# A change to a kernel

A Trainium2 kernel in raw Bass. Each change is traced through the code before it is run; then its result is given, and at the end why.

## The inputs

From the reference program:

~~~python
D_MODEL = 1024
BATCH = 1
SEQ = 128
DEPTH = 1
DEC_BATCH = 1
DEC_SEQ = 1024
PAST_LEN = 256
GRID_W = 64
MIX_WIDTH = D_MODEL
HG_WIDTH = MIX_WIDTH // 2
HG_HEAD_DIM = 128
HG_HEADS = HG_WIDTH // HG_HEAD_DIM
ATT_WIDTH = MIX_WIDTH - HG_WIDTH
HEAD_DIM = 64
N_HEADS = ATT_WIDTH // HEAD_DIM
N_KV_HEADS = 2
KV_WIDTH = N_KV_HEADS * HEAD_DIM
IN_WIDTH = 5 * HG_WIDTH + ATT_WIDTH + 2 * KV_WIDTH
D_FF = 128 * ((8 * D_MODEL // 3 + 127) // 128)
CHUNK = 16
Q_BLOCK = 128
ROPE_THETA = 10000.0
N_MOD = 9
ALPHA = (2.0 * DEPTH) ** 0.25
BETA = (8.0 * DEPTH) ** -0.25
LN_EPS = 1e-6
RMS_EPS = 1e-6
f32 = jnp.float32
kernel_name = "hymba_hgrn2_gqa_macaron_deepnorm_prefix_dit_step"
_drawn_inputs = setup_inputs
def setup_inputs(seed: int = 0) -> dict:
    key = jax.random.key(seed)
    ks = jax.random.split(key, 24)
    nrm = lambda k, shape, scale: scale * jax.random.normal(k, shape, f32)
    d = D_MODEL
    col_scale = jnp.ones((IN_WIDTH,), f32)
    col_scale = col_scale.at[HG_WIDTH:2 * HG_WIDTH].set(BETA).at[IN_WIDTH - KV_WIDTH:].set(BETA)
    return {
        "x_prompt": nrm(ks[0], (BATCH, SEQ, d), 1.0),
        "x_sample": nrm(ks[1], (DEC_BATCH, DEC_SEQ, d), 1.0),
        "cache_k": nrm(ks[2], (DEC_BATCH, DEPTH, PAST_LEN, N_KV_HEADS, HEAD_DIM), 1.0),
        "cache_v": nrm(ks[3], (DEC_BATCH, DEPTH, PAST_LEN, N_KV_HEADS, HEAD_DIM), 0.5),
        "state_hgrn_fwd": nrm(ks[4], (DEC_BATCH, DEPTH, HG_HEADS, HG_HEAD_DIM, HG_HEAD_DIM), 0.5),
        "state_hgrn_bwd": nrm(ks[5], (DEC_BATCH, DEPTH, HG_HEADS, HG_HEAD_DIM, HG_HEAD_DIM), 0.5),
        "c": nrm(ks[6], (DEC_BATCH, d), 1.0),
        "c_ctx": nrm(ks[7], (d,), 1.0),
        "w_mod": nrm(ks[8], (DEPTH, d, N_MOD * d), 0.5 * d ** -0.5),
        "b_mod": nrm(ks[9], (DEPTH, N_MOD * d), 0.02),
        "w_ffn1_in": nrm(ks[10], (DEPTH, d, 2 * D_FF), BETA * d ** -0.5),
        "w_ffn1_out": nrm(ks[11], (DEPTH, D_FF, d), BETA * D_FF ** -0.5),
        "w_ffn2_in": nrm(ks[12], (DEPTH, d, 2 * D_FF), BETA * d ** -0.5),
        "w_ffn2_out": nrm(ks[13], (DEPTH, D_FF, d), BETA * D_FF ** -0.5),
        "w_in": nrm(ks[14], (DEPTH, d, IN_WIDTH), d ** -0.5) * col_scale,
        "w_out": nrm(ks[15], (DEPTH, MIX_WIDTH, d), BETA * MIX_WIDTH ** -0.5),
        "q_norm_g": 1.0 + nrm(ks[16], (DEPTH, HEAD_DIM), 0.05),
        "k_norm_g": 1.0 + nrm(ks[17], (DEPTH, HEAD_DIM), 0.05),
        "hg_norm_g": 1.0 + nrm(ks[18], (DEPTH, HG_WIDTH), 0.05),
        "lb_logits_fwd": nrm(ks[19], (DEPTH + 1, HG_WIDTH), 0.5),
        "lb_logits_bwd": nrm(ks[20], (DEPTH + 1, HG_WIDTH), 0.5),
        "ln_g": 1.0 + nrm(ks[21], (DEPTH, 3, d), 0.05),
        "ln_b": nrm(ks[22], (DEPTH, 3, d), 0.02),
    }
def setup_inputs(seed=0):
    import zlib
    import numpy as np
    out = dict(_drawn_inputs(seed))
    spreads = {}
    factors = {'cache_k': 8.0,
     'cache_v': 8.0,
     'state_hgrn_fwd': 8.0,
     'state_hgrn_bwd': 8.0,
     'w_ffn1_in': 3.286,
     'w_ffn1_out': 3.288,
     'w_ffn2_in': 3.384,
     'w_ffn2_out': 3.376,
     'q_norm_g': 8.0,
     'hg_norm_g': 8.0}
    for name, (base, spread) in spreads.items():
        noise = np.random.default_rng([zlib.crc32(name.encode()), seed]).standard_normal(out[name].shape)
        drawn = base * np.exp(spread * noise) if base else spread * noise
        out[name] = __import__('jax').numpy.asarray(drawn.astype(out[name].dtype))
    for name, factor in factors.items():
        out[name] = (out[name] * factor).astype(out[name].dtype)
    return out
~~~

## The kernel

This version passes the check below. Parts that the changes do not touch are left out, as marked.

~~~python
from contextlib import ExitStack
import numpy as np
import concourse.bass as bass
from concourse import mybir
ALU = mybir.AluOpType
ACT = mybir.ActivationFunctionType
F32 = mybir.dt.float32
F16 = mybir.dt.float16
F32R = mybir.dt.float32r
I32 = mybir.dt.int32
AX_X = mybir.AxisListType.X
P = 128
# ... lines 13 to 16 left out
NT = TOK // P
CTX_T = N_LAT // P
# ... lines 19 to 26 left out
HGH = 4
NH, NKV, DH = 8, 2, 64
QW, KVW = NH * DH, NKV * DH
# ... lines 30 to 42 left out
PASSES = ((0, 0), (0, 1), (1, 0))
# ... lines 44 to 55 left out
        self.eng, self.sem, self.n = eng, sem, 0
# ... lines 57 to 61 left out
    def begin(self, i, per, before=0):
# ... lines 63 to 76 left out
    return nc.vector.tensor_reduce(out, x, AX_X, ALU.max, apply_absolute_value=True)
class Feed:
    def __init__(self, K, ctx, nc, tag, src, tmp, banks, scale_i, shift_i):
        self.K, self.nc, self.src, self.tmp, self.banks = K, nc, src, tmp, banks
        self.scale_i, self.shift_i = scale_i, shift_i
        sem = lambda n: K.semaphore(f"{tag}_{n}")
        self.turned, self.affine, self.hi, self.lo = sem("turned"), sem("affine"), sem("feed_hi"), sem("feed_lo")
# ... lines 84 to 92 left out
    def turn(self, pe, wait_chunk):
        for c in range(NCH):
            wait_chunk(c)
            for k in range(KT):
                self.turn_piece(pe, c, k)
    def scale(self, act, chunks=range(NCH)):
        K, nc, nb = self.K, self.nc, len(self.banks)
# ... lines 100 to 114 left out
        K, nc = self.K, self.nc
# ... lines 116 to 122 left out
        self.K, self.nc, self.ln_i, self.gate_i = K, nc, ln_i, gate_i
        self.res_src, self.out_dst, self.gB, self.bB, self.xo = res_src, out_dst, gB, bB, xo
        sem = lambda n: K.semaphore(f"{tag}_{n}")
# ... lines 126 to 136 left out
        K = self.K
# ... lines 138 to 175 left out
    def unit(self, dve, t, Y):
        dve.wait_ge(self.bn, t + 1)
        dve.wait_ge(self.rstd, t + 1)
        nc = self.nc
        nc.vector.tensor_scalar(Y[:, t, :], Y[:, t, :], self.mv[:, t, 0:1], self.rs[:, t:t + 1],
                                ALU.subtract, ALU.mult).then_inc(self.z, 1)
        if t == 0:
            dve.wait_ge(self.rows, 32)
        else:
            dve.wait_ge(self.stored, 16 * t)
        dve.wait_ge(self.z, t + 1)
        self.link(nc.vector.tensor_tensor(self.xo, Y[:, t, :], self.gB, ALU.mult))
        nc.vector.tensor_tensor(self.xo, self.xo, self.bB, ALU.add).then_inc(self.xo_done, 1)
# ... lines 189 to 198 left out
class Modulation:
# ... lines 200 to 203 left out
    def __init__(self, K, nc, place, banks):
        self.K, self.nc = K, nc
        sem = lambda n: K.semaphore(f"mod_{n}")
# ... lines 207 to 230 left out
        K, rows1, rows2 = self.K, self.rows1, self.rows2
        turned = lambda a: a.rearrange("(j p) -> j p", p=P)
# ... lines 233 to 269 left out
        nc, K = self.nc, self.K
# ... lines 271 to 281 left out
        nc, K = self.nc, self.K
# ... lines 283 to 323 left out
        K = self.K
# ... lines 325 to 337 left out
        nc, K = self.nc, self.K
# ... lines 339 to 342 left out
        for i, c0 in enumerate((C_LBF, C_LBB)):
# ... lines 344 to 348 left out
        nc, K, link, bounds = self.nc, self.K, self.link, self.bounds
# ... lines 350 to 361 left out
    def step(self, dve, n):
        nc = self.nc
        g, s = n // self.STEPS, n % self.STEPS
        k, v = s // 2, s % 2
        load = 4 * g + k // 2
        w = self.ring[load % 4][:, k % 2, :]
        acc, factor = self.acc[:, v, :], self.silu[:, k, v:v + 1]
        if v == 0 and k % 2 == 0:
            dve.wait_ge(self.w_in[load % 4], 16 * (load // 4 + 3))
        if s == 0:
            if g:
                dve.wait_ge(self.summed, g)
            if self.ORDER[g] in self.ROWS:
                dve.wait_ge(self.base_in, 16 * (self.ROWS.index(self.ORDER[g]) + 1))
        if s >= 2:
            dve.wait_ge(self.stepped, n - 1)
            ins = nc.vector.scalar_tensor_tensor(acc, w, factor, acc, ALU.mult, ALU.add)
        elif self.ORDER[g] in self.ROWS:
            ins = nc.vector.scalar_tensor_tensor(acc, w, factor, self.base[:], ALU.mult, ALU.add)
        else:
            ins = nc.vector.tensor_scalar(acc, w, factor, None, ALU.mult)
        ins.then_inc(self.stepped, 1)
    def late_columns(self, dve):
        nc, K, M, link, bounds, ncol = self.nc, self.K, self.K.mod, self.link, self.bounds, self.ncol
# ... lines 386 to 411 left out
        nc, K, link, bounds = self.nc, self.K, self.link, self.bounds
# ... lines 413 to 419 left out
def ffn_phase(nc, K, place, banks, tag, w_in, w_out, res_src, out_dst, gate_i, ln_i, feed_i, unit_i, first=False):
    with ExitStack() as ctx:
        sem = lambda n: K.semaphore(f"{tag}_{n}")
        Y = K.Y
# ... lines 424 to 446 left out
        pa, pu, py = banks[0:2], banks[2:4], banks[4:7]
# ... lines 448 to 457 left out
        block = ctx.enter_context(nc.Block())
# ... lines 459 to 715 left out
        def _(dve):
# ... lines 717 to 776 left out
            def add(i, t, fresh=False):
                for half in range(2):
# ... lines 779 to 783 left out
                    else:
                        ins = nc.vector.scalar_tensor_tensor(dst, py[m % 3], hq[:], dst, ALU.mult, ALU.add)
# ... lines 786 to 900 left out
        def _(gp):
            if mod:
                mod.constants(gp)
            norm.pool(gp)
def qkv_phase(nc, K, place, banks):
    NH10 = NH + NKV
    with ExitStack() as ctx:
        sem = lambda n: K.semaphore(f"qkv_{n}")
# ... lines 909 to 922 left out
        hi, lo, acc, left = sem("w_hi"), sem("w_lo"), sem("accumulated"), sem("left_psum")
# ... lines 924 to 927 left out
        block = ctx.enter_context(nc.Block())
        @block.sync
        def _(sp):
            def load(m):
                col = pieces[m]
                sp.dma_start(wraw[m % 2][:], wv[:, :, col:col + W]).then_inc(raw_in[m % 2], 16)
            load(0)
            load(1)
            sp.dma_start(g[:, 0, :], K.q_g.broadcast_to([P, DH])).then_inc(consts, 16)
            sp.dma_start(g[:, 1, :], K.k_g.broadcast_to([P, DH])).then_inc(consts, 16)
            for i in range(2):
                sp.dma_start(tab[:, i], K.rope[i].rearrange("(t p) d -> p t d", p=P)).then_inc(consts, 16)
            sp.wait_ge(lo, 1)
            load(2)
            sp.wait_ge(left, 3 * NT)
            sp.dma_start(K.new_v, K.V[:, CTX_T, :]).then_inc(cached, 16)
            sp.wait_ge(roped, NT)
            sp.dma_start(K.new_k, K.QK[:, CTX_T, QW:]).then_inc(cached, 16)
            sp.wait_ge(cached, 32)
        @block.tensor
        def _(pe):
# ... lines 949 to 970 left out
        def _(act):
            for m in range(len(pieces)):
# ... lines 973 to 975 left out
                nc.scalar.activation(w[m % 2][0][:], wraw[m % 2][:], ACT.Copy, scale=ws[:, m:m + 1]).then_inc(hi, 1)
                if m >= 1:
                    for t in range(NT):
                        u = (m - 1) * NT + t
                        act.wait_ge(acc, u + 1)
                        nc.scalar.activation(K.QK[:, t, (m - 1) * W:m * W], banks[u % 4][:, 0:W], ACT.Copy,
                                             scale=winv[:, m - 1:m]).then_inc(left, 1)
            m = NP - 1
            for t in range(NT + 1):
                if t < NT:
# ... lines 986 to 988 left out
                    nc.scalar.activation(K.V[:, t, :], banks[u % 4][:, KVW:W], ACT.Copy, scale=winv[:, m:m + 1]).then_inc(left, 1)
# ... lines 990 to 992 left out
                    nc.scalar.activation(sq[t % 2][:], K.QK[:, t, :], ACT.Square).then_inc(squared, 1)
        @block.gpsimd
        def _(gp):
            link = Chain(gp, pchain)
            link(nc.gpsimd.memset(half[:], -0.5))
            for t in range(NT):
                gp.wait_ge(summed, t + 1)
                link(nc.gpsimd.tensor_scalar(ss[:, t, :], ss[:, t, :], 1.0 / DH, EPS, ALU.mult, ALU.add))
                nc.gpsimd.tensor_tensor(ss[:, t, :], ss[:, t, :], half[:], ALU.pow).then_inc(rstd, 1)
        @block.vector
        def _(dve):
# ... lines 1004 to 1009 left out
            for m in range(NP):
                dve.wait_ge(w_spread, m + 1)
                link(nc.vector.tensor_reduce(wmax[:, m:m + 1], p_spread[m][:, 0:P], AX_X, ALU.max))
                power_of_two(nc, link, wmax[:, m:m + 1], wq[:, m:m + 1], ws[:, m:m + 1])
                nc.vector.tensor_tensor(winv[:, m:m + 1], wq[:, m:m + 1], K.unit_a[:, 1:2], ALU.mult).then_inc(w_scale, 1)
                dve.wait_ge(hi, m + 1)
                nc.vector.scalar_tensor_tensor(w[m % 2][1][:], wraw[m % 2][:], ws[:, m:m + 1], w[m % 2][0][:],
                                               ALU.mult, ALU.subtract).then_inc(lo, 1)
# ... lines 1018 to 1020 left out
            def normed(t):
                dve.wait_ge(rstd, t + 1)
                x = K.QK[:, t, :].rearrange("p (h d) -> p h d", d=DH)
                link(nc.vector.tensor_tensor(x, x, ss[:, t, :].unsqueeze(2).broadcast_to([P, NH10, DH]), ALU.mult))
                for i, a, b in ((0, 0, NH), (1, NH, NH10)):
                    ins = nc.vector.tensor_tensor(x[:, a:b, :], x[:, a:b, :], g[:, i, :].unsqueeze(1).broadcast_to([P, b - a, DH]), ALU.mult)
                    link(ins)
                cos = tab[:, 0, t, :].unsqueeze(1).broadcast_to([P, NH10, DH])
                A, B = ra[:].rearrange("p (h d) -> p h d", d=DH), rb[:].rearrange("p (h c s e) -> p h c s e", h=NH10, c=2, s=2)
                link(nc.vector.tensor_tensor(A, x, cos, ALU.mult))
                x5 = K.QK[:, t, :].rearrange("p (h c s e) -> p h c s e", h=NH10, c=2, s=2)
                sin = tab[:, 1, t, :].rearrange("p (c s e) -> p c s e", c=2, s=2)
                for s in range(2):
                    link(nc.vector.tensor_tensor(B[:, :, :, s, :], x5[:, :, :, 1 - s, :],
                                                 sin[:, :, s, :].unsqueeze(1).broadcast_to([P, NH10, 2, DH // 4]), ALU.mult))
                nc.vector.tensor_tensor(K.QK[:, t, :], ra[:], rb[:], ALU.add).then_inc(roped, 1)
                dve.wait_ge(roped, t + 1)
            for t in range(NT + 1):
                if t < NT:
                    dve.wait_ge(squared, t + 1)
                    nc.vector.tensor_reduce(ss[:, t, :], sq[t % 2][:].rearrange("p (h d) -> p h d", d=DH), AX_X, ALU.add).then_inc(summed, 1)
                if t >= 1:
                    normed(t - 1)
def attention_phase(nc, K, place, banks):
    HPK = NH // NKV
    with ExitStack() as ctx:
        sem = lambda n: K.semaphore(f"att_{n}")
# ... lines 1048 to 1270 stand in the diff
    with ExitStack() as ctx:
        sem = lambda n: K.semaphore(f"scan_{n}")
        raw = place("scan_w_raw", [P, 5, KT, P])
        W = [[place(f"scan_w_{s}_{x}", [P, KT, P], F16) for x in ("hi", "lo")] for s in range(2)]
        rmax, wmax, wq, ws, winv = (place(f"scan_w_{n}", [P, 5]) for n in ("row_max", "max", "unit", "scale", "inverse"))
        spread = place("scan_w_max_spread", [P, 5 * P])
        q, acc = place("scan_q", [P, TOK]), place("scan_out", [P, TOK])
        v, v_next = place("scan_v", [P, NT, P]), place("scan_v_next", [P, NT, P])
        B = [[place(f"scan_buf_{d}_{i}", [P, TOK]) for i in range(4)] for d in range(2)]
        kb = place("ke_blocks", [P, 4, 4, P])
        S = place("states", [P, NSC, P])
        am = [place(f"weights_{i}", [P, 4 * P]) for i in range(2)]
        reset = place("scan_reset", [P, CH])
        mask = [place(f"mask_{d}", [P, P]) for d in range(2)]
        ones = place("ones", [P, P])
        zero = place("zero_state", [P, P])
        init = [place(f"init_state_{d}", [P, P]) for d in range(2)]
        fin = [place(f"final_state_{d}", [P, P]) for d in range(2)]
        sc = [place(f"chunk_sums_{d}", [P, 3, NSC]) for d in range(2)]
        lb = place("lower_bounds", [P, 3, 2, HGH])
        cur = place("head_cols", [P, 7])
# ... lines 1292 to 1304 left out
        COLS = [HGW, 4 * HGW, 0, 2 * HGW, 3 * HGW]
        FIRST = [0, NT, NT + NCH, NT + 2 * NCH, NT + 3 * NCH]
        NBLK, NU = len(COLS), NT + 4 * NCH
# ... lines 1308 to 1327 left out
        block = ctx.enter_context(nc.Block())
        @block.sync
        def _(sp):
            def initial(h):
                for d, src in enumerate((K.state_f, K.state_b)):
                    sp.dma_start(init[d][:], src[bass.ds(h, 1)].rearrange("o k v -> (o k) v")).then_inc(init_in, 16)
            def final(h):
                for d, dst in enumerate((K.new_f, K.new_b)):
                    sp.dma_start(dst[bass.ds(h, 1)].rearrange("o k v -> (o k) v"), fin[d][:]).then_inc(stored, 16)
            def load(h, b):
                sp.dma_start(raw[:, b], wv[:, :, COLS[b] + h * P:COLS[b] + (h + 1) * P]).then_inc(raw_in, 16)
            def spread_max(h):
# ... lines 1340 to 1342 left out
                sp.dma_start(spread[:], K.spread[0:5, :].rearrange("j p -> (j p)").unsqueeze(0).broadcast_to([P, NBLK * P])).then_inc(w_spread, 16)
# ... lines 1344 to 1365 left out
        def _(gp):
            link = Chain(gp, pchain)
            link(nc.gpsimd.memset(kb[:], 0.0))
            link(nc.gpsimd.memset(zero[:], 0.0))
            link(nc.gpsimd.memset(ones[:], 1.0))
            link(nc.gpsimd.memset(reset[:], 1.0))
            link(nc.gpsimd.memset(view_chunks(reset)[:, :, 0:1], 0.0))
            for d in range(2):
                m3 = view_chunks(mask[d])
                link(nc.gpsimd.memset(mask[d][:], 1.0))
                link(nc.gpsimd.affine_select(out=m3, in_=m3, compare_op=ALU.is_ge, fill=0.0, base=0,
                                             pattern=[[-SCAN, CPT], [0, SCAN]], channel_multiplier=1))
                link(nc.gpsimd.affine_select(out=m3, in_=m3, compare_op=ALU.is_ge, fill=0.0, base=SCAN - 1,
                                             pattern=[[SCAN, CPT], [0, SCAN]], channel_multiplier=-1))
                s = (1, -1)[d]
                link(nc.gpsimd.affine_select(out=mask[d][:], in_=mask[d][:], compare_op=ALU.is_ge, fill=0.0, base=0,
                                             pattern=[[s, P]], channel_multiplier=-s))
            gp.sem_inc(ready, 1)
        @block.tensor
        def _(pe):
# ... lines 1386 to 1403 left out
            def turn(h, d, r):
                R = h * RPH + 3 * d + r
                if r == 0:
                    pe.wait_ge(factors, h * 2 + d + 1)
                pe.wait_ge(kb_s, R + 1)
                for j, t in enumerate(rounds[d][r]):
                    last = nc.tensor.transpose(tr[:, j * P:(j + 1) * P], B[d][0][:, t * P:(t + 1) * P], K.ident[:])
                last.then_inc(kt_s, 1)
            def scan_round(h, d, r, nxt):
                _, Bq, Bi, Bd = B[d]
                tiles = rounds[d][r]
# ... lines 1415 to 1475 left out
        def _(act):
# ... lines 1477 to 1483 left out
            def evacuate(h, outputs):
                for u in outputs:
# ... lines 1486 to 1488 left out
                    if b == V_:
                        if i == 0:
                            act.wait_ge(v_ok, h + 1)
                        ins = nc.scalar.activation(v_next[:, i, :], proj[u % 3][:, 0:P], ACT.Copy, scale=winv[:, b:b + 1])
                    else:
# ... lines 1494 to 1496 left out
                        ins = nc.scalar.activation(dst, proj[u % 3][:, 0:CH], ACT.Sigmoid if b >= F0 else ACT.Silu,
                                                   scale=winv[:, b:b + 1])
# ... lines 1499 to 1516 left out
            def blocks(h, d, r):
                tiles = rounds[d][r]
# ... lines 1519 to 1735 left out
def mix_out_phase(nc, K, place, banks):
    with ExitStack() as ctx:
        sem = lambda n: K.semaphore(f"mixout_{n}")
        Y = K.Y
# ... lines 1740 to 1747 left out
        py = K.wide[2:4]
# ... lines 1749 to 1753 left out
        block = ctx.enter_context(nc.Block())
        @block.sync
        def _(sp):
            sp.dma_start(raw[:], wv).then_inc(raw_in, 16)
            norm.load(sp, lambda: None)
        @block.tensor
        def _(pe):
            pe.wait_ge(o_max, 1)
            spread_max(nc, K, banks[0][:, 0:P], otop[:]).then_inc(o_spread, 1)
            for t in range(NT):
                if t >= 2:
                    pe.wait_ge(y_taken, t - 1)
                n = 0
                for k in range(KT):
                    if t == 0:
                        pe.wait_ge(w_lo, k + 1)
                        pe.wait_ge(o_lo, k + 1)
                    for a, w in PASSES:
                        for half in range(2):
                            last = nc.tensor.matmul(py[t % 2][:, half * 512:(half + 1) * 512],
                                                    K.A[a][:, k, t * P:(t + 1) * P], wo[w][:, k, half * 512:(half + 1) * 512],
                                                    start=(n == 0), stop=(n == 3 * KT - 1))
                        n += 1
                last.then_inc(y_ready, 1)
            feed.turn(pe, lambda c: pe.wait_ge(norm.z, TPC * (c + 1)))
        @block.scalar
        def _(act):
            act.wait_ge(w_scale, 1)
            for k in range(KT):
                nc.scalar.activation(wo[0][:, k, :], raw[:, k, :], ACT.Copy, scale=ws[:, k:k + 1]).then_inc(w_hi, 1)
            act.wait_ge(o_scale, 1)
            for k in range(KT):
                nc.scalar.activation(K.A[0][:, k, :], K.O[:, k, :], ACT.Copy, scale=ofac[:, k:k + 1]).then_inc(o_hi, 1)
            feed.scale(act)
# ... lines 1788 to 1826 left out
        def _(gp):
            norm.pool(gp)
# ... lines 1829 to 1833 left out
    col = (n % GRID_W).astype(np.float32)[:, None] * inv
# ... lines 1835 to 1847 left out
    K.nc, K.held = nc, []
    place = Plan(nc, (nc.sbuf_base + 63) // 64 * 64)
    K.ident = place("ident", [P, P])
    K.mod = place("mod_cols", [P, 72, 2])
    K.cols = place("param_cols", [P, C_END])
    K.lbd = place("lb_logit_difference", [P, 2, HGH])
    K.unit_a = place("act_units", [P, 3])
    K.A = [place("act_hi", [P, KT, TOK], F16), place("act_lo", [P, KT, TOK], F16)]
    K.o_at = place.at
    K.Y = place("Y", [P, NT, D])
    phase = place.at
    mix = Plan(nc, K.o_at)
    K.O = mix("mix_out_T", [P, KT, TOK])
    mix_at = mix.at
    K.QK = mix("qk_rows", [P, NT, QW + KVW])
    K.V = mix("v_rows", [P, NT, KVW])
    att_at = mix.at
    K.scan_links = 91
    with ExitStack() as ctx:
        psum = ctx.enter_context(nc.psum_tensor("psum", [P, 4096], F32))
        K.score_banks = psum[:, 0:2560]
        K.wide = [psum[:, 1024 * i:1024 * (i + 1)] for i in range(4)]
        banks = [psum[:, 512 * i:512 * (i + 1)] for i in range(8)]
        K.mod_rows = nc.dram_tensor("mod_rows", (2, N_MOD * D), F32).ap()
        K.spread = nc.dram_tensor("partition_maxima", (8, P), F32).ap()
        x1 = nc.dram_tensor("x_after_1", (TOK, D), F32).ap()
        x2 = nc.dram_tensor("x_after_2", (TOK, D), F32).ap()
        K.x_rows = lambda t: K.x_sample[0, t * P:(t + 1) * P, :] if t < CTX_T else K.x_prompt[0]
        K.x1_rows = lambda t: x1[t * P:(t + 1) * P, :]
        K.x2_rows = lambda t: x2[t * P:(t + 1) * P, :]
# ... lines 1878 to 1898 left out
    K, arrays = Kernel(), {}
    def declare(attr, array):
        arrays["in_" + attr] = np.ascontiguousarray(array)
        K.__dict__[attr] = nc.dram_tensor("in_" + attr, arrays["in_" + attr].shape, F32, kind="ExternalInput").ap()
# ... lines 1903 to 1906 left out
        K.__dict__[name] = nc.dram_tensor("out_" + name, shape, F32, kind="ExternalOutput").ap()
    K.ln_g, K.ln_b = K.ln_g[0], K.ln_b[0]
    K.cache_k, K.cache_v = K.cache_k[0, 0], K.cache_v[0, 0]
    K.state_f, K.state_b = K.state_f[0, 0], K.state_b[0, 0]
    K.new_f, K.new_b = K.new_f[0, 0], K.new_b[0, 0]
    K.new_k = K.new_k[0, 0].rearrange("t h d -> t (h d)")
    K.new_v = K.new_v[0, 0].rearrange("t h d -> t (h d)")
# ... lines 1914 to 1916 left out
~~~

## The check

Each version is built for the chip and then run in the instruction-level simulator with its race detector on. The run must end, and the outputs must be finite and agree with the reference within bounds. A version can fail by a data race, a semaphore race, a deadlock, NaN or inf, wrong values, a read of memory that it has not written, or a refusal by the build. The simulator fills memory that was never written with NaN and refuses most reads of bytes that still belong to an earlier tile.

## Change 1, to the kernel above

~~~diff
--- before.py
+++ after.py
@@ -1048,223 +1048,353 @@
         NKT = 2 + NT
         LATK = 2 + CTX_T
         SC = DH ** -0.5
-        kT = [place(f"kT_{x}", [P, NKT * P], F32R) for x in ("hi", "lo")]
+        NPT = 4
+        NU = NT * NKV
+        ks = [place(f"k_stack_{kv}", [P, NKT * P], F32R) for kv in range(NKV)]
         vs = place("v_hi_lo", [P, NKT, NKV, 2, DH], F32R)
-        qs = place("q_stage", [P, HPK, NKV, DH])
-        qT = [place(f"qT_{x}", [P, HPK * P], F32R) for x in ("hi", "lo")]
+        qT = [[place(f"qT_{i}_{x}", [P, HPK * P], F32R) for x in ("hi", "lo")] for i in range(2)]
         spare = Plan(nc, K.o_at)
         pr = [[(spare if i == 0 and s < 3 else place)(f"probs_{i}_{s}", [P, LATK * P]) for s in range(HPK)] for i in range(2)]
         assert spare.at <= K.o_at + 4 * HGH * TOK
-        pt = [[place(f"probsT_{i}_{x}", [P, HPK * P], F32R) for x in ("hi", "lo")] for i in range(2)]
+        pt = [[place(f"probsT_{i}_{x}", [P, HPK * P], F32R) for x in ("hi", "lo")] for i in range(NPT)]
         ck, cv = place("cache_k_rows", [P, 2, KVW]), place("cache_v_rows", [P, 2, KVW])
-        nm = place("neg_max", [P, 2, HPK])
-        rsum = place("prob_sums", [P, 2, HPK])
-        rinv = place("prob_sum_inverse", [P, HPK])
-        rrow = place("inverse_rows", [DH, HPK * P])
+        low = place("score_min", [P, 2, HPK])
+        rsum, rinv = place("prob_sums", [P, 2, HPK]), place("prob_sum_inverse", [P, 2, HPK])
+        dg = [place(f"inverse_diagonal_{i}", [P, HPK, P]) for i in range(2)]
         lowh = place("pv_low_half", [DH, HPK * P])
-        osum = place("pv_sum", [DH, HPK * P])
+        kk = [place(f"k_twice_{kv}", [P, NKT, 2, DH]) for kv in range(NKV)]
+        qq = [place(f"q_twice_{i}", [P, HPK, 2, DH]) for i in range(2)]
         S5 = K.score_banks
         T = [banks[5], banks[6]]
         OB = banks[7]
-        cache_in, k_t, k_hi, k_lo, v_hi, v_lo = (sem(n) for n in ("cache_in", "k_turned", "k_hi", "k_lo", "v_hi", "v_lo"))
-        q_st, q_t, q_hi, q_lo = (sem(n) for n in ("q_staged", "q_turned", "q_hi", "q_lo"))
-        qk, mx, nmx, ex, rc = (sem(n) for n in ("scores", "max", "neg_max", "exp", "inverse"))
-        p_t, p_hi, p_lo, pv = (sem(n) for n in ("probs_turned", "probs_hi", "probs_lo", "pv"))
-        r_m, r_c, o_low, o_sum, o_out = (sem(n) for n in ("rows_made", "rows_copied", "low_copied", "o_summed", "o_out"))
+        cache_in, q_twice, v_hi, v_lo, turned, hi, lo = (
+            sem(n) for n in ("cache_in", "q_twice", "v_hi", "v_lo", "turned", "hi", "lo"))
+        k_twice = [sem(f"k_twice_{kv}") for kv in range(NKV)]
+        s_main, s_tail, s_min, ex, inverse, diagonal = (
+            sem(n) for n in ("scores", "score_tails", "score_min", "exp", "inverse", "diagonal"))
+        pv, low_out, added = sem("pv"), sem("low_copied"), sem("o_added")
         block = ctx.enter_context(nc.Block())
-        ktile = lambda n: (ck[:, n, :] if n < 2 else K.QK[:, n - 2, QW:])
-        kbatches = [list(range(a, min(a + 4, NKT))) for a in range(0, NKT, 4)]
-        NU = CTX_T * NKV
-        def unit(t, kv):
-            if isinstance(t, int) and t == CTX_T:
-                return dict(t=t, kv=kv, u=NU + kv, kt=[NKT - 1], b0=NU * LATK + kv)
-            u = t * NKV + kv
-            return dict(t=t, kv=kv, u=u, kt=list(range(LATK)), b0=u * LATK)
-        def cuts(prev):
-            n = len(prev["kt"]) if prev else 0
-            edges = [-(-n * s // HPK) for s in range(HPK + 1)]
-            return [range(edges[s], edges[s + 1]) for s in range(HPK)]
-        def run(eng, step):
-            step(unit(0, 0), None, None)
-            step(unit(0, 1), unit(0, 0), None)
-            step(unit(1, 0), unit(0, 1), unit(0, 0))
-            with eng.Fori(1, CTX_T - 1, 1) as t:
-                step(unit(t, 1), unit(t, 0), unit(t - 1, 1))
-                step(unit(t + 1, 0), unit(t, 1), unit(t, 0))
-            L = CTX_T - 1
-            step(unit(L, 1), unit(L, 0), unit(L - 1, 1))
-            step(unit(CTX_T, 0), unit(L, 1), unit(L, 0))
-            step(unit(CTX_T, 1), unit(CTX_T, 0), unit(L, 1))
-            step(None, unit(CTX_T, 1), unit(CTX_T, 0))
-            step(None, None, unit(CTX_T, 1))
-        def score_pieces(cur, s):
-            if len(cur["kt"]) == 1:
-                return [((NKT - 1) * P, P, 1536 * (s % 2))]
-            if s % 2 == 0:
-                return [(0, 512, 0), (512, 512, 512), (1024, 256, 1024)]
-            return [(256, 512, 1536), (768, 512, 2048), (0, 256, 1280)]
-        def score_view(cur, s):
-            if len(cur["kt"]) == 1:
+        KB = [(0, 4), (4, 8), (8, NKT)]
+        def keys(u):
+            return range(LATK) if u < NKV * CTX_T else range(NKT - 1, NKT)
+        def full(u):
+            return u < NKV * CTX_T
+        tiles = [len(keys(u)) for u in range(NU)]
+        first = [sum(tiles[:u]) for u in range(NU + 1)]
+        turn_at, query_at, key_at = {}, {}, {}
+        n_turns = 0
+        for b in range(3):
+            key_at[0, b] = n_turns
+            n_turns += 1
+        query_at[0] = n_turns
+        n_turns += 1
+        for b in range(3):
+            key_at[1, b] = n_turns
+            n_turns += 1
+        query_at[1] = n_turns
+        n_turns += 1
+        for u in range(NU):
+            for n in range(LATK):
+                if n == 8 and u + 2 < NU:
+                    query_at[u + 2] = n_turns
+                    n_turns += 1
+                if n < tiles[u]:
+                    turn_at[u, n] = n_turns
+                    n_turns += 1
+        def score_view(u, s):
+            if not full(u):
                 return S5[:, 1536 * (s % 2):1536 * (s % 2) + P]
             return S5[:, 1280 * (s % 2):1280 * (s % 2) + LATK * P]
-        def needs_queries(cur):
-            return cur is not None and cur["kv"] == 0
         @block.sync
         def _(sp):
             sp.dma_start(ck[:], K.cache_k.rearrange("(t p) h d -> p t (h d)", p=P)).then_inc(cache_in, 16)
             sp.dma_start(cv[:], K.cache_v.rearrange("(t p) h d -> p t (h d)", p=P)).then_inc(cache_in, 16)
         @block.tensor
         def _(pe):
-            pe.wait_ge(cache_in, 32)
-            for n, batch in enumerate(kbatches):
-                if n >= 2:
-                    pe.wait_ge(k_lo, n - 1)
-                for i, kt in enumerate(batch):
-                    last = nc.tensor.transpose(T[n % 2][:, i * P:(i + 1) * P], ktile(kt), K.ident[:])
-                last.then_inc(k_t, 1)
-            pe.wait_ge(k_lo, len(kbatches))
+            def bank_of(i):
+                if i >= 2:
+                    pe.wait_ge(lo, i - 1)
+                return T[i % 2]
+            def turn_keys(kv, b):
+                if b == 0:
+                    pe.wait_ge(k_twice[kv], 2)
+                bank = bank_of(key_at[kv, b])
+                for j, kt in enumerate(range(*KB[b])):
+                    last = nc.tensor.transpose(bank[:, j * P:(j + 1) * P], kk[kv][:, kt].rearrange("p x d -> p (x d)"), K.ident[:])
+                last.then_inc(turned, 1)
+            def turn_queries(u):
+                if u >= NU:
+                    return
+                pe.wait_ge(q_twice, u + 1)
+                bank = bank_of(query_at[u])
+                for j in range(HPK):
+                    last = nc.tensor.transpose(bank[:, j * P:(j + 1) * P], qq[u % 2][:, j].rearrange("p x d -> p (x d)"), K.ident[:])
+                last.then_inc(turned, 1)
+            def scores(u, s, col, key, width):
+                for x in range(2):
+                    last = nc.tensor.matmul(S5[:, col:col + width], qT[u % 2][x][:, s * P:(s + 1) * P],
+                                            ks[u % NKV][:, key:key + width], start=(x == 0), stop=(x == 1))
+                return last
+            def main(u, s):
+                if not 0 <= u < NU:
+                    return
+                h = u * HPK + s
+                pe.wait_ge(lo, query_at[u] + 1)
+                if h >= 2:
+                    pe.wait_ge(ex, h - 1)
+                if not full(u):
+                    scores(u, s, 1536 * (s % 2), (NKT - 1) * P, P).then_inc(s_main, 1)
+                elif s % 2 == 0:
+                    scores(u, s, 0, 0, 512)
+                    scores(u, s, 512, 512, 512).then_inc(s_main, 1)
+                else:
+                    scores(u, s, 1536, 256, 512)
+                    scores(u, s, 2048, 768, 512).then_inc(s_main, 1)
+            def tails(u, pair):
+                if not 0 <= u < NU or not full(u):
+                    return
+                h = u * HPK + 2 * pair
+                pe.wait_ge(lo, query_at[u] + 1)
+                if h:
+                    pe.wait_ge(ex, h)
+                scores(u, 2 * pair, 1024, 1024, 256)
+                scores(u, 2 * pair + 1, 1280, 0, 256).then_inc(s_tail, 1)
+            def turn(u, n):
+                if u < 0 or n >= tiles[u]:
+                    return
+                if n == 0:
+                    pe.wait_ge(diagonal, u + 1)
+                bank = bank_of(turn_at[u, n])
+                for j in range(HPK):
+                    last = nc.tensor.matmul(bank[:, j * P:(j + 1) * P], pr[u % 2][j][:, n * P:(n + 1) * P], dg[u % 2][:, j, :],
+                                            start=True, stop=True)
+                last.then_inc(turned, 1)
+            def values(u, n):
+                if u < 0 or n >= tiles[u]:
+                    return
+                g = first[u] + n
+                pe.wait_ge(lo, turn_at[u, n] + 1)
+                if n == 0 and u:
+                    pe.wait_ge(added, u)
+                v = vs[:, keys(u)[n], u % NKV].rearrange("p x d -> p (x d)")
+                for x in range(2):
+                    last = nc.tensor.matmul(OB, v, pt[g % NPT][x][:], start=(n == 0 and x == 0),
+                                            stop=(n == tiles[u] - 1 and x == 1))
+                last.then_inc(pv, 1)
+            for b in range(3):
+                turn_keys(0, b)
+            turn_queries(0)
+            turn_keys(1, 0)
+            tails(0, 0)
+            main(0, 0)
+            turn_keys(1, 1)
+            main(0, 1)
+            turn_keys(1, 2)
+            turn_queries(1)
+            main(0, 2)
+            tails(0, 1)
+            main(0, 3)
+            pe.wait_ge(lo, key_at[1, 2] + 1)
             pe.wait_ge(v_lo, 2)
-            def values(prev, n):
-                pe.wait_ge(p_lo, prev["b0"] + n + 3)
-                if n == 0:
-                    pe.wait_ge(o_sum, prev["u"] + 1)
-                cnt = len(prev["kt"])
-                for x in range(2):
-                    last = nc.tensor.matmul(OB, vs[:, prev["kt"][n], prev["kv"]].rearrange("p x d -> p (x d)"), pt[n % 2][x][:],
-                                            start=(n == 0 and x == 0), stop=(n == cnt - 1 and x == 1))
-                last.then_inc(pv, 1)
-            def turn(prev, n):
-                if n == 0:
-                    pe.wait_ge(ex, (prev["u"] + 1) * HPK + 2)
-                    pe.wait_ge(p_lo, prev["b0"] + 2)
-                else:
-                    pe.wait_ge(p_lo, prev["b0"] + n + 1)
-                if n == 1:
-                    pe.wait_ge(r_c, prev["u"] + 1)
-                for j in range(HPK):
-                    last = nc.tensor.transpose(T[n % 2][:, j * P:(j + 1) * P],
-                                               pr[prev["kv"]][j][:, n * P:(n + 1) * P], K.ident[:])
-                last.then_inc(p_t, 1)
-                if n >= 1:
-                    values(prev, n - 1)
-            def step(cur, prev, fin):
-                if needs_queries(cur):
-                    pe.wait_ge(q_st, cur["t"] + 1)
-                    for j in range(HPK):
-                        last = nc.tensor.transpose(T[0][:, j * P:(j + 1) * P], qs[:, j].rearrange("p k d -> p (k d)"), K.ident[:])
-                    last.then_inc(q_t, 1)
-                    pe.wait_ge(q_lo, cur["t"] + 1)
-                for s, blocks in enumerate(cuts(prev)):
-                    if cur:
-                        a0, a1 = cur["kv"] * DH, (cur["kv"] + 1) * DH
-                        for i, (key, width, col) in enumerate(score_pieces(cur, s)):
-                            if i == 0:
-                                pe.wait_ge(ex, cur["u"] * HPK + s + 1)
-                            if i == 2:
-                                pe.wait_ge(ex, cur["u"] * HPK + s + 2)
-                            for n, (a, b) in enumerate(PASSES):
-                                last = nc.tensor.matmul(S5[:, col:col + width], qT[a][a0:a1, s * P:(s + 1) * P],
-                                                        kT[b][a0:a1, key:key + width], start=(n == 0), stop=(n == 2))
-                        last.then_inc(qk, 1)
-                    if prev:
-                        for n in blocks:
-                            turn(prev, n)
-                if prev:
-                    values(prev, len(prev["kt"]) - 1)
-                    pe.wait_ge(rc, prev["u"] + 1)
-                    pe.wait_ge(r_c, prev["u"] + 1)
-                    for j in range(HPK):
-                        last = nc.tensor.matmul(T[1][0:DH, j * P:(j + 1) * P], rinv[:, j:j + 1].broadcast_to([P, DH]),
-                                                K.ident[:], start=True, stop=True)
-                    last.then_inc(r_m, 1)
-            run(pe, step)
+            tails(1, 0)
+            main(1, 0)
+            for u in range(NU):
+                turn(u, 0)
+                main(u + 1, 1)
+                turn(u, 1)
+                main(u + 1, 2)
+                turn(u, 2)
+                values(u, 0)
+                turn(u, 3)
+                values(u, 1)
+                tails(u + 1, 1)
+                turn(u, 4)
+                turn(u, 5)
+                values(u, 2)
+                main(u + 1, 3)
+                turn(u, 6)
+                values(u, 3)
+                turn(u, 7)
+                values(u, 4)
+                values(u, 5)
+                turn_queries(u + 2)
+                values(u, 6)
+                turn(u, 8)
+                values(u, 7)
+                turn(u, 9)
+                tails(u + 2, 0)
+                main(u + 2, 0)
+                values(u, 8)
+                values(u, 9)
         @block.scalar
         def _(act):
-            act.sem_inc(ex, 2)
-            act.sem_inc(r_c, 1)
+            def keys_hi(kv, b):
+                i = key_at[kv, b]
+                c0, wd = KB[b][0] * P, (KB[b][1] - KB[b][0]) * P
+                act.wait_ge(turned, i + 1)
+                nc.scalar.activation(ks[kv][:, c0:c0 + wd], T[i % 2][:, 0:wd], ACT.Copy).then_inc(hi, 1)
+            def queries_hi(u):
+                if u >= NU:
+                    return
+                i = query_at[u]
+                act.wait_ge(turned, i + 1)
+                nc.scalar.activation(qT[u % 2][0][:], T[i % 2], ACT.Copy, scale=-SC).then_inc(hi, 1)
+            def probs_hi(u, n):
+                if n >= tiles[u]:
+                    return
+                i, g = turn_at[u, n], first[u] + n
+                act.wait_ge(turned, i + 1)
+                if g >= NPT:
+                    act.wait_ge(pv, g - NPT + 1)
+                nc.scalar.activation(pt[g % NPT][0][:], T[i % 2], ACT.Copy).then_inc(hi, 1)
+            def exponents(u, s):
+                if u >= NU:
+                    return
+                act.wait_ge(s_min, u * HPK + s + 1)
+                if s == 0 and u >= 2:
+                    act.wait_ge(turned, turn_at[u - 2, tiles[u - 2] - 1] + 1)
+                nc.scalar.activation(pr[u % 2][s][:, 0:tiles[u] * P], score_view(u, s), ACT.Exp, bias=low[:, u % 2, s:s + 1],
+                                     scale=-1.0, accum_out=rsum[:, u % 2, s:s + 1]).then_inc(ex, 1)
+            def low_half(u):
+                act.wait_ge(pv, first[u + 1])
+                if u:
+                    act.wait_ge(added, u)
+                nc.scalar.copy(lowh[:], OB[DH:P, :]).then_inc(low_out, 1)
+            nc.scalar.activation(kk[1][:, 2:NKT], K.QK[:, :, QW + DH:QW + 2 * DH].unsqueeze(2).broadcast_to([P, NT, 2, DH]),
+                                 ACT.Copy).then_inc(k_twice[1], 1)
             act.wait_ge(cache_in, 32)
+            nc.scalar.activation(kk[1][:, 0:2], ck[:, :, DH:2 * DH].unsqueeze(2).broadcast_to([P, 2, 2, DH]), ACT.Copy).then_inc(k_twice[1], 1)
+            for b in range(3):
+                keys_hi(0, b)
+            queries_hi(0)
+            keys_hi(1, 0)
+            exponents(0, 0)
+            keys_hi(1, 1)
+            exponents(0, 1)
+            keys_hi(1, 2)
+            queries_hi(1)
+            exponents(0, 2)
             nc.scalar.activation(vs[:, 0:2, :, 0, :], cv[:].rearrange("p t (h d) -> p t h d", h=NKV), ACT.Copy).then_inc(v_hi, 1)
             nc.scalar.activation(vs[:, 2:NKT, :, 0, :], K.V[:].rearrange("p t (h d) -> p t h d", h=NKV), ACT.Copy).then_inc(v_hi, 1)
-            for n, batch in enumerate(kbatches):
-                act.wait_ge(k_t, n + 1)
-                c0, wd = batch[0] * P, len(batch) * P
-                nc.scalar.activation(kT[0][:, c0:c0 + wd], T[n % 2][:, 0:wd], ACT.Copy).then_inc(k_hi, 1)
-            def step(cur, prev, fin):
-                if needs_queries(cur):
-                    act.wait_ge(q_t, cur["t"] + 1)
-                    nc.scalar.activation(qT[0][:], T[0], ACT.Copy).then_inc(q_hi, 1)
-                for s, blocks in enumerate(cuts(prev)):
-                    for n in blocks:
-                        act.wait_ge(p_t, prev["b0"] + n + 1)
-                        act.wait_ge(pv, prev["b0"] + (n + 1 if len(prev["kt"]) > 1 else 2))
-                        nc.scalar.activation(pt[n % 2][0][:], T[n % 2], ACT.Copy).then_inc(p_hi, 1)
-                    if cur:
-                        act.wait_ge(nmx, cur["u"] * HPK + s + 1)
-                        nc.scalar.activation(pr[cur["kv"]][s][:, 0:len(cur["kt"]) * P], score_view(cur, s), ACT.Exp,
-                                             bias=nm[:, cur["kv"], s:s + 1], scale=SC,
-                                             accum_out=rsum[:, cur["kv"], s:s + 1]).then_inc(ex, 1)
-                if prev:
-                    act.wait_ge(r_m, prev["u"] + 2)
-                    act.wait_ge(o_out, prev["u"] + 1)
-                    nc.scalar.copy(rrow[:], T[1][0:DH, :]).then_inc(r_c, 1)
-                    act.wait_ge(pv, prev["b0"] + len(prev["kt"]) + 2)
-                    nc.scalar.copy(lowh[:], OB[DH:P, :]).then_inc(o_low, 1)
-            run(act, step)
+            exponents(0, 3)
+            exponents(1, 0)
+            for u in range(NU):
+                probs_hi(u, 0)
+                probs_hi(u, 1)
+                probs_hi(u, 2)
+                exponents(u + 1, 1)
+                probs_hi(u, 3)
+                probs_hi(u, 4)
+                probs_hi(u, 5)
+                exponents(u + 1, 2)
+                probs_hi(u, 6)
+                probs_hi(u, 7)
+                exponents(u + 1, 3)
+                queries_hi(u + 2)
+                probs_hi(u, 8)
+                probs_hi(u, 9)
+                low_half(u)
+                exponents(u + 2, 0)
         @block.vector
         def _(dve):
-            for s, credit in ((p_lo, 2), (pv, 2), (o_sum, 1), (r_m, 1), (o_out, 1)):
-                dve.sem_inc(s, credit)
+            def keys_lo(kv, b):
+                i = key_at[kv, b]
+                c0, wd = KB[b][0] * P, (KB[b][1] - KB[b][0]) * P
+                dve.wait_ge(hi, i + 1)
+                nc.vector.tensor_tensor(ks[kv][DH:P, c0:c0 + wd], T[i % 2][DH:P, 0:wd], ks[kv][DH:P, c0:c0 + wd].bitcast(F32),
+                                        ALU.subtract).then_inc(lo, 1)
+            def queries_lo(u):
+                if u >= NU:
+                    return
+                i = query_at[u]
+                dve.wait_ge(hi, i + 1)
+                nc.vector.scalar_tensor_tensor(qT[u % 2][1][:], T[i % 2], -SC, qT[u % 2][0][:].bitcast(F32),
+                                               ALU.mult, ALU.subtract).then_inc(lo, 1)
+            def probs_lo(u, n):
+                if n >= tiles[u]:
+                    return
+                i, g = turn_at[u, n], first[u] + n
+                dve.wait_ge(hi, i + 1)
+                nc.vector.tensor_tensor(pt[g % NPT][1][:], T[i % 2], pt[g % NPT][0][:].bitcast(F32), ALU.subtract).then_inc(lo, 1)
+            def least(u, s):
+                if u >= NU:
+                    return
+                h = u * HPK + s
+                dve.wait_ge(s_main, h + 1)
+                if full(u):
+                    dve.wait_ge(s_tail, 2 * u + s // 2 + 1)
+                if s % 2:
+                    dve.wait_ge(ex, h)
+                nc.vector.tensor_reduce(low[:, u % 2, s:s + 1], score_view(u, s), AX_X, ALU.min).then_inc(s_min, 1)
+            def inverses(u):
+                if u >= NU:
+                    return
+                dve.wait_ge(ex, (u + 1) * HPK)
+                nc.vector.reciprocal(rinv[:, u % 2, :], rsum[:, u % 2, :]).then_inc(inverse, 1)
+            def add_halves(u):
+                dve.wait_ge(low_out, u + 1)
+                kt0, t = HGH + 2 * (u % NKV), u // NKV
+                for par in range(2):
+                    heads = lambda x: x.rearrange("p (a b q) -> p a b q", b=2, q=P)[:, :, par, :]
+                    last = nc.vector.tensor_tensor(K.O[par * DH:(par + 1) * DH, kt0:kt0 + 2, t * P:(t + 1) * P],
+                                                   heads(OB[0:DH, :]), heads(lowh[:]), ALU.add)
+                last.then_inc(added, 1)
+            nc.vector.tensor_copy(kk[0][:, 2:NKT], K.QK[:, :, QW:QW + DH].unsqueeze(2).broadcast_to([P, NT, 2, DH])).then_inc(k_twice[0], 1)
+            dve.wait_ge(cache_in, 32)
+            nc.vector.tensor_copy(kk[0][:, 0:2], ck[:, :, 0:DH].unsqueeze(2).broadcast_to([P, 2, 2, DH])).then_inc(k_twice[0], 1)
+            for b in range(3):
+                keys_lo(0, b)
+            queries_lo(0)
+            keys_lo(1, 0)
+            least(0, 0)
+            keys_lo(1, 1)
+            least(0, 1)
+            keys_lo(1, 2)
+            queries_lo(1)
+            least(0, 2)
+            least(0, 3)
             dve.wait_ge(v_hi, 2)
             nc.vector.tensor_tensor(vs[:, 0:2, :, 1, :], cv[:].rearrange("p t (h d) -> p t h d", h=NKV),
                                     vs[:, 0:2, :, 0, :].bitcast(F32), ALU.subtract).then_inc(v_lo, 1)
             nc.vector.tensor_tensor(vs[:, 2:NKT, :, 1, :], K.V[:].rearrange("p t (h d) -> p t h d", h=NKV),
                                     vs[:, 2:NKT, :, 0, :].bitcast(F32), ALU.subtract).then_inc(v_lo, 1)
-            for n, batch in enumerate(kbatches):
-                dve.wait_ge(k_hi, n + 1)
-                c0, wd = batch[0] * P, len(batch) * P
-                nc.vector.tensor_tensor(kT[1][:, c0:c0 + wd], T[n % 2][:, 0:wd], kT[0][:, c0:c0 + wd].bitcast(F32),
-                                        ALU.subtract).then_inc(k_lo, 1)
-            def stage(t):
-                if not (isinstance(t, int) and t == 0):
-                    dve.wait_ge(q_t, t)
-                q4 = K.QK[:, bass.ds(t, 1), 0:QW].rearrange("p o (k j d) -> p o k j d", k=NKV, j=HPK)
-                for kv in range(NKV):
-                    ins = nc.vector.tensor_copy(qs[:, :, kv, :], q4[:, 0, kv, :, :])
-                ins.then_inc(q_st, 1)
-            def step(cur, prev, fin):
-                if needs_queries(cur):
-                    stage(cur["t"])
-                    dve.wait_ge(q_hi, cur["t"] + 1)
-                    nc.vector.tensor_tensor(qT[1][:], T[0], qT[0][:].bitcast(F32), ALU.subtract).then_inc(q_lo, 1)
-                for s, blocks in enumerate(cuts(prev)):
-                    if prev and s == 0:
-                        dve.wait_ge(ex, (prev["u"] + 1) * HPK + 2)
-                        dve.wait_ge(r_m, prev["u"] + 1)
-                        nc.vector.reciprocal(rinv[:], rsum[:, prev["kv"], :]).then_inc(rc, 1)
-                    if cur:
-                        h = cur["u"] * HPK + s
-                        dve.wait_ge(qk, h + 1)
-                        m = nm[:, cur["kv"], s:s + 1]
-                        nc.vector.reduce_max(m, score_view(cur, s), AX_X).then_inc(mx, 1)
-                        dve.wait_ge(mx, h + 1)
-                        nc.vector.tensor_scalar(m, m, -SC, None, ALU.mult).then_inc(nmx, 1)
-                    if fin and s == 0:
-                        dve.wait_ge(o_low, fin["u"] + 1)
-                        nc.vector.tensor_tensor(osum[:], OB[0:DH, :], lowh[:], ALU.add).then_inc(o_sum, 1)
-                        dve.wait_ge(o_sum, fin["u"] + 2)
-                        dve.wait_ge(r_c, fin["u"] + 2)
-                        kt0 = HGH + 2 * fin["kv"]
-                        for par in range(2):
-                            v = lambda x: x[:].rearrange("p (a b q) -> p a b q", b=2, q=P)[:, :, par, :]
-                            last = nc.vector.tensor_tensor(K.O[par * DH:(par + 1) * DH, kt0:kt0 + 2, bass.ds(fin["t"] * P, P)],
-                                                           v(osum), v(rrow), ALU.mult)
-                        last.then_inc(o_out, 1)
-                        dve.wait_ge(o_out, fin["u"] + 2)
-                    for n in blocks:
-                        dve.wait_ge(p_hi, prev["b0"] + n + 1)
-                        nc.vector.tensor_tensor(pt[n % 2][1][:], T[n % 2], pt[n % 2][0][:].bitcast(F32),
-                                                ALU.subtract).then_inc(p_lo, 1)
-            run(dve, step)
+            inverses(0)
+            least(1, 0)
+            for u in range(NU):
+                probs_lo(u, 0)
+                least(u + 1, 1)
+                probs_lo(u, 1)
+                probs_lo(u, 2)
+                probs_lo(u, 3)
+                least(u + 1, 2)
+                probs_lo(u, 4)
+                probs_lo(u, 5)
+                least(u + 1, 3)
+                probs_lo(u, 6)
+                probs_lo(u, 7)
+                inverses(u + 1)
+                queries_lo(u + 2)
+                probs_lo(u, 8)
+                probs_lo(u, 9)
+                least(u + 2, 0)
+                add_halves(u)
+        @block.gpsimd
+        def _(gp):
+            def double(u):
+                if u >= NU:
+                    return
+                if u >= 2:
+                    gp.wait_ge(turned, query_at[u - 2] + 1)
+                t, kv = u // NKV, u % NKV
+                q = K.QK[:, t, kv * HPK * DH:(kv + 1) * HPK * DH].rearrange("p (j d) -> p j d", d=DH)
+                nc.gpsimd.tensor_copy(qq[u % 2][:], q.unsqueeze(2).broadcast_to([P, HPK, 2, DH])).then_inc(q_twice, 1)
+            double(0)
+            double(1)
+            for u in range(NU):
+                double(u + 2)
+                gp.wait_ge(inverse, u + 1)
+                nc.gpsimd.tensor_tensor(dg[u % 2][:], K.ident[:].unsqueeze(1).broadcast_to([P, HPK, P]),
+                                        rinv[:, u % 2, :].unsqueeze(2).broadcast_to([P, HPK, P]), ALU.mult).then_inc(diagonal, 1)
 def view_chunks(x):
     return x[:].rearrange("p (c s) -> p c s", s=SCAN)
 def hgrn_phase(nc, K, place, banks):
~~~

### Trace

1. The diff, in order.
   - Placements: `kT` becomes `ks[kv]`. `qs`, `rrow` and `osum` go. `qT` gets two slots, `pt` four (`NPT`). `dg`, `kk` and `qq` are new, and `nm` becomes `low`.
   - Semaphores are renamed: `turned`, `hi`, `lo`, `k_twice[kv]`, `q_twice`, `s_main`, `s_tail`, `s_min`, `ex`, `inverse`, `diagonal`, `pv`, `low_out`, `added`. Initial credits go.
   - Index tables `turn_at`, `query_at`, `key_at`, `first` replace the `Fori`.
   - PE, ACT and DVE programs are rewritten over T (banks 5, 6), OB (bank 7) and S5 (banks 0-4). GpSimd gets a program.

2. Space. NT=9, NKT=11, LATK=10, NU=18. Bytes per partition: `ks` 11264, `vs` 11264, `qT` 8192, five placed `pr` 25600, `pt` 16384, `ck`/`cv` 2048, `dg` 4096, `lowh` 2048, `kk` 11264, `qq` 4096, about 100 of small ones: about 96.4 KB. Below them, `A` 36864, `O` 36864, `QK` 23040, `V` 4608 and a few KB of columns bring the end to roughly 201 KB against about 208 KiB, if the phase starts at `att_at`. The call is left out, but this leaves over 10 KB. The spare part is 3*5120=15360 <= 18432.

3. Arithmetic of the scores. `kk` holds each key row twice, so a transpose gives k on partitions 0-63 and again on 64-127. ACT rounds all into `ks`; DVE replaces `ks[kv][DH:P]` by T minus the rounded value. `qT[..][0]` is rounded -SC*q twice, `[1]` its remainder. Two matmuls sum (qhi+qlo)(khi+klo). The result is -SC*s; the minimum is minus the maximum, and `scale=-1.0, bias=low` gives exp(SC*s - max). Sign agrees.

4. Score columns. Even head: keys 0:512, 512:1024, tail 1024:1280 at columns 0, 512, 1024. Odd: tail keys 0:256 at 1280, then 256:768 at 1536 and 768:1280 at 2048. The view at 1280 reads keys in order. Both tails share bank 2; does the second `start` spoil the first? The Trainium skill's page on PSUM says it clears bits over the bank, not data, and the first pair of matmuls is finished. Sound.

5. Probability product: `pr` as stationary against `dg` gives out[key,q]=pr[q,key]*rinv[q]. `dg` is ident times `rinv`, finite. Normalization moves ahead of P·V, and `add_halves` only adds. Head j=2a+b goes to `par`=b, tile `kt0`+a, as in the removed multiply. `pr[0][0..2]` lie in O's tiles 0-3, while the output goes to tiles 4-7, so no overlap.

6. Turn indices. Keys 0: 0,1,2; query 0: 3; keys 1: 4,5,6; query 1: 7. Unit 0: n=0..7 at 8..15, query 2 at 16, n=8,9 at 17,18. PE issues this sequence, ACT issues its `hi` copies in it, and DVE its `lo` in it. `query_at[17]` is made in u=15; units 16 and 17 have one tile and make none. The shared counters thus mean what each wait assumes.

7. T bank reuse. `bank_of(i)` waits `lo >= i-1`, so item i-2 is done by DVE, which itself waited for `hi`. ACT on item i+2 cannot meet DVE on item i. No same-bank read pair.

8. Bank 2 is the delicate one: could DVE read an odd head while ACT reads the even one? `if s % 2: dve.wait_ge(ex, h)` makes the even exponent finish first. Could DVE's even head of the next pair meet ACT's odd exponent? It waits `s_tail`, and that tail waited `ex >= h` for all earlier heads. For units 16, 17 the views are in banks 0 and 3 only; `main(16,1)` waits `ex >= 64`, so unit 15 has left bank 3. `main(16,0)` waits 63, and head 63 uses banks 2-4. Separate.

9. Main score reuse: head h waits `ex >= h-1`, meaning head h-2 done, the same half. Exponent completion implies its minimum was completed.

10. Start-up. PE: three key turns, query 0, `turn_keys(1,0)` (lo>=3), `tails(0,0)` (lo>=4), `main(0,0)`. DVE then makes `least(0,0)`, ACT `exponents(0,0)`. `turn_queries(1)` needs lo>=6, reached after `least(0,0)`. `tails(0,1)` needs ex>=2: `least(0,1)` needs ex>=1 and `main(0,1)`, both earlier. `v_lo` follows `least(0,3)`, whose `main(0,3)` precedes PE's wait; ACT places `v_hi` before `exponents(0,3)`, while DVE's `least(0,3)` needs only ex>=3. `tails(1,0)` needs ex=4, which arrives. No cycle.

11. Middle trip, u=5. `turn(5,0)` waits diagonal 6: GpSimd after `inverses(5)` in trip 4. `main(6,1)` waits ex 24, present. `main(6,2)` waits 25, given by `exponents(6,0)` at the end of trip 4. `tails(6,1)` needs ex 26: ACT gives it after `probs_hi(5,2)`, with `least(6,1)` after `probs_lo(5,0)`. `turn(5,3)` waits for item 1's lo only. `main(6,3)` needs 26. `probs_hi(5,4)` needs `values(5,0)`, already issued. `tails(7,0)` needs 28: `least(6,3)` follows `probs_lo(5,5)`, its exponent `probs_hi(5,7)`. Then `values(5,9)`, `low_half(5)`, `add_halves(5)`; DVE's earlier `least(7,0)` needs only `main(7,0)`, placed before `values(5,8)`. All advance.

12. Last trips. u=16: `turn(16,0)`, `main(17,1)` (ex>=68), `main(17,2)` (ex>=69, given in trip 15), `values(16,0)` (added>=16), `main(17,3)` (ex>=70). `inverses(17)` gets 72. u=17 has one turn and value, key tile 10. Terminates.

13. Slot reuse. `qT[u%2]`: `queries_hi(u+2)` waits a turn issued after `main(u,3)`; the TensorE page says matmuls complete in program order. `pt[g%4][0]` waits `pv >= g-3`; its low part follows `hi`. `pr[u%2]` waits the last turn of u-2. `dg`, `rinv` and `rsum` are covered through `ex`, whose head 0 waited that turn. `low` follows through `s_main` and `ex`. `qq` waits `turned >= query_at[u-2]+1`. OB waits `added`, and `low_half` waits both `pv` and `added`.

14. Same-engine dependencies: does any new DVE result feed the next DVE instruction unsynchronised? `low` goes to ACT, `rinv` to GpSimd, `kk[0]` to PE; `keys_lo` reads ACT's bytes. `kk[1]` goes from ACT to PE behind `k_twice[1] >= 2`, and each semaphore has one incrementing engine.

15. Legality. GpSimd touches only SBUF. Matmul dtypes pair F32R with F32R or F32 with F32. DVE reads one PSUM operand at most. `keys_lo` starts all operands at partition 64. Doubling patterns have three free dimensions.

16. Forecast: no fault survives. The riskiest access is DVE's odd-head read of bank 2 beside ACT, closed by `dve.wait_ge(ex, h)`. The remaining doubt is in left-out placement and builder checks.

Verdict before the run: it passes the check (chance of passing: 88 in 100).

### Result

The version passed the check. It also gave the right result on a Trainium2 chip.

## Why change 1 passed

A near version failed with a data race:

~~~text
RaceCondition: Single-core race (core 0)
WRITE(k_twice_0_9671) without proper synchronization with prior op READ(k_twice_0_9671) which is PE instruction #5396, but this WRITE is only synchronized with PE instructions through #5395.
Prior Instruction I-9683 :  PE Matmult wait:S[att_k_twice]>=2 out=[dt.float32@psum_set+2560:[[4096, 128], [1, 128]]] in=[dt.float32@ident_49_set:[[128, 128], [1, 128]], dt.float32@k_twice_0_9671_set:[[1408, 128], [1, 128]]] start_tensor_calc=True stop_tensor_calc=True is_transpose=True tile_size=(128, 128) tile_position=(0, 0) 
[cut]
~~~

From that version to this one:

~~~diff
--- before.py
+++ after.py
@@ -1068,6 +1068,7 @@
         T = [banks[5], banks[6]]
         OB = banks[7]
-        cache_in, k_twice, q_twice, v_hi, v_lo, turned, hi, lo = (
-            sem(n) for n in ("cache_in", "k_twice", "q_twice", "v_hi", "v_lo", "turned", "hi", "lo"))
+        cache_in, q_twice, v_hi, v_lo, turned, hi, lo = (
+            sem(n) for n in ("cache_in", "q_twice", "v_hi", "v_lo", "turned", "hi", "lo"))
+        k_twice = [sem(f"k_twice_{kv}") for kv in range(NKV)]
         s_main, s_tail, s_min, ex, inverse, diagonal = (
             sem(n) for n in ("scores", "score_tails", "score_min", "exp", "inverse", "diagonal"))
@@ -1117,5 +1118,5 @@
             def turn_keys(kv, b):
                 if b == 0:
-                    pe.wait_ge(k_twice, 2 * kv + 2)
+                    pe.wait_ge(k_twice[kv], 2)
                 bank = bank_of(key_at[kv, b])
                 for j, kt in enumerate(range(*KB[b])):
@@ -1261,7 +1262,7 @@
                 nc.scalar.copy(lowh[:], OB[DH:P, :]).then_inc(low_out, 1)
             nc.scalar.activation(kk[1][:, 2:NKT], K.QK[:, :, QW + DH:QW + 2 * DH].unsqueeze(2).broadcast_to([P, NT, 2, DH]),
-                                 ACT.Copy).then_inc(k_twice, 1)
+                                 ACT.Copy).then_inc(k_twice[1], 1)
             act.wait_ge(cache_in, 32)
-            nc.scalar.activation(kk[1][:, 0:2], ck[:, :, DH:2 * DH].unsqueeze(2).broadcast_to([P, 2, 2, DH]), ACT.Copy).then_inc(k_twice, 1)
+            nc.scalar.activation(kk[1][:, 0:2], ck[:, :, DH:2 * DH].unsqueeze(2).broadcast_to([P, 2, 2, DH]), ACT.Copy).then_inc(k_twice[1], 1)
             for b in range(3):
                 keys_hi(0, b)
@@ -1339,7 +1340,7 @@
                                                    heads(OB[0:DH, :]), heads(lowh[:]), ALU.add)
                 last.then_inc(added, 1)
-            nc.vector.tensor_copy(kk[0][:, 2:NKT], K.QK[:, :, QW:QW + DH].unsqueeze(2).broadcast_to([P, NT, 2, DH])).then_inc(k_twice, 1)
+            nc.vector.tensor_copy(kk[0][:, 2:NKT], K.QK[:, :, QW:QW + DH].unsqueeze(2).broadcast_to([P, NT, 2, DH])).then_inc(k_twice[0], 1)
             dve.wait_ge(cache_in, 32)
-            nc.vector.tensor_copy(kk[0][:, 0:2], ck[:, :, 0:DH].unsqueeze(2).broadcast_to([P, 2, 2, DH])).then_inc(k_twice, 1)
+            nc.vector.tensor_copy(kk[0][:, 0:2], ck[:, :, 0:DH].unsqueeze(2).broadcast_to([P, 2, 2, DH])).then_inc(k_twice[0], 1)
             for b in range(3):
                 keys_lo(0, b)
~~~

The easiest place to break is the start of the key transposes. DVE fills `kk[0]` with two `tensor_copy` calls and ACT fills `kk[1]` with two `activation` calls. PE guards the reads with `pe.wait_ge(k_twice[kv], 2)`. Each semaphore now has one incrementing engine, and its total is 2, so reaching 2 means both copies of that `kk` are complete.

In the near version all four copies raised one `k_twice`, and PE waited for `2 * kv + 2`. For kv 0 the value 2 could come from both ACT copies, or one copy from each engine, while part of `kk[0]` was still unwritten. The message shows exactly that wait, `S[att_k_twice]>=2`, on a PE transpose reading `k_twice_0_9671`, with a WRITE of the same tensor unordered against it. The read pattern covers 128 elements from the tensor's start, which is tile 0, so the write is likely DVE's copy into `kk[0][:, 0:2]`; the message does not name it. The kv 1 wait for 4 needed every copy, so only the first wait was weak.

The deciding rule comes from the code's counts and the message: a count below the total, on a semaphore that two engines raise with nothing ordering their increments, does not say whose copy has finished.

The trace in hindsight. The forecast was right. Step 14 decided it: "each semaphore has one incrementing engine", with `kk[0]` and `kk[1]` each handed over to PE. It does not work out what a shared count would permit, and step 16 ranks bank 2 as riskiest instead; that access is also closed, by `dve.wait_ge(ex, h)`.

A false step, number 11: "needs only `main(7,0)`". `least(7,0)` also waits `s_tail >= 15`; `tails(7,0)`, issued just before `main(7,0)`, supplies it, so the conclusion stands.

Step 2 rested on the left-out phase call and step 16 left placement and builder checks open; the pass settles both. The chip run gave the right result.

To carry over. When copies of two buffers are split between two engines, check for each consumer wait whether its count can be reached by the other buffer's increments before its own buffer is complete.
